# A change to a kernel

A Trainium2 kernel in raw Bass. Each change is traced through the code before it is run; then its result is given, and at the end why.

## The inputs

From the reference program:

~~~python
D_MODEL = 1024
BATCH = 1
SEQ = 512
DEPTH = 1
CHUNK = 64
N_PREV_CHUNKS = 8
BAND_CHUNKS = N_PREV_CHUNKS + 1
N_HEADS = 16
HEAD_DIM = 64
D_ATTN = N_HEADS * HEAD_DIM
D_CONV = D_MODEL
CONV_WIDTH = 3
MAX_REL = 256
D_FF = 4 * D_MODEL
N_BRANCHES = 2
EPS = 1e-6
NEG_INF = -1e30
DEPTH_2 = 2
F32 = jnp.float32
N_MIXERS = 4
GRID_W = 64
MEM_LEN = 256
NORM_EPS = 1e-6
ATT_HEADS = 16
ATT_KV_HEADS = 4
ATT_HEAD_DIM = D_MODEL // ATT_HEADS
ATT_Q_W = ATT_HEADS * ATT_HEAD_DIM
ATT_KV_W = ATT_KV_HEADS * ATT_HEAD_DIM
ROPE_THETA = 10000.0
WINDOW = 128
ATT_BLOCK = 128
NA_ROWS_MAX = 8
NA_COLS = 16
NA_QCOLS = 16
NA_KCOLS = NA_QCOLS + NA_COLS
X_HEADS = 4
X_HEAD_DIM = 128
X_W = X_HEADS * X_HEAD_DIM
HG_KEY_DIM = 128
HG_HEADS = D_MODEL // HG_KEY_DIM
HG_VAL_DIM = D_MODEL // HG_HEADS
HG_W = HG_HEADS * HG_KEY_DIM
HG_CHUNK = 16
SSM_INNER = 2 * D_MODEL
SSM_HEAD_DIM = 64
SSM_HEADS = SSM_INNER // SSM_HEAD_DIM
SSM_GROUPS = 8
SSM_HEADS_PER_GROUP = SSM_HEADS // SSM_GROUPS
def setup_inputs(seed=0):
    out = dict(first_inputs(seed))
    for name, value in second_inputs(seed + 1).items():
        if name != "x":
            out[name + "_2"] = value
    return out
def setup_inputs(seed=0):
    import zlib
    import numpy as np
    out = dict(_drawn_inputs(seed))
    spreads = {}
    factors = {'q_norm_g': 8.0,
     'k_norm_g': 8.0,
     'conv_b': 4.901,
     'b_gate': 8.0,
     'mem_norm_g_2': 4.602,
     'a_sink_2': 8.0,
     'b_lb_logits_2': 60.632,
     'ffn_conv_b_2': 4.283,
     'b_norm_g_2': 8.0}
    for name, (base, spread) in spreads.items():
        noise = np.random.default_rng([zlib.crc32(name.encode()), seed]).standard_normal(out[name].shape)
        drawn = base * np.exp(spread * noise) if base else spread * noise
        out[name] = jnp.asarray(drawn.astype(out[name].dtype))
    for name, factor in factors.items():
        out[name] = (out[name] * factor).astype(out[name].dtype)
    return out
~~~

## The kernel

This version passes the check below. Parts that the changes do not touch are left out, as marked.

~~~python
import itertools
from contextlib import ExitStack
import numpy as np
import concourse.bass as bass
from concourse import mybir
F32 = mybir.dt.float32
F32R = mybir.dt.float32r
ALU = mybir.AluOpType
ACT = mybir.ActivationFunctionType
P = 128
T = 512
D = 1024
DT = D // P
BLOCKS = T // P
# ... lines 15 to 17 left out
RING = 6
SLOT_TILES = 8
BANKS = 4
# ... lines 21 to 28 stand in the diff
X_HEADS = 4
FF2 = 2816 // P
HG_HEADS, HG_CHUNK = 8, 16
# ... lines 32 to 40 stand in the diff
    ("a_in", 16, 8), *[(name, BANKS, 8) for name in MEMORY], ("a_out", 8, 12), ("ffn_in0", 2 * FF2, 8), ("ffn_out0", 8, FF2),
    ("b_in", 44, 8), ("b_out", 8, 12), ("ffn_in1", 2 * FF2, 8), ("ffn_out1", 8, FF2),
# ... lines 43 to 60 left out
CONST_W = _at
# ... lines 62 to 68 left out
class Stage:
    def __init__(self, name, cbs, kt, first_slot, first_cb, prev):
        self.name, self.cbs, self.kt = name, cbs, kt
        self.first_slot, self.first_cb, self.prev = first_slot, first_cb, prev
        self.slots = cbs * kt // SLOT_TILES
        self.lead = name in LEAD
        self.free = None
    def made(self, c):
        if self.lead and c < BANKS:
            return self.first_slot + BANKS * self.kt // SLOT_TILES
        if self.kt % SLOT_TILES == 0:
# ... lines 80 to 92 stand in the diff
            if not extra:
                last[bank] = (st, c)
class Order:
    def __init__(self, eng, own):
        self.eng, self.own, self.count, self.last = eng, own, {}, None
    def wait(self):
        if self.last is not None:
            self.eng.wait_ge(*self.last)
    def __call__(self, ins, sem=None):
        sem = self.own if sem is None else sem
        ins.then_inc(sem, 1)
        self.count[sem] = self.count.get(sem, 0) + 1
        self.last = (sem, self.count[sem])
        return self.last
def f32(ap):
    return ap.bitcast(F32)
class Joined:
    def __init__(self, first, tiles, second):
        self.first, self.tiles, self.second = first, tiles, second
    def __getitem__(self, index):
# ... lines 113 to 122 stand in the diff
    prev = None
    for name, cbs, kt in STAGES:
# ... lines 125 to 130 left out
    with ExitStack() as ctx:
        def sem(name):
            return ctx.enter_context(nc.semaphore(name))
        KB = 1024
        base = (nc.sbuf_base + 63) // 64 * 64
        def sb(name, shape, offset, dtype=F32):
            return nc.alloc_sbuf_tensor_at(name, [P] + list(shape), dtype, offset=base + offset)
# ... lines 138 to 141 left out
        h_hi = sb("h_hi", [DT, T], 64 * KB, F32R)
        h_lo = sb("h_lo", [DT, T], 80 * KB, F32R)
        consts = sb("consts", [CONST_W], 96 * KB)
        at = 96 * KB + -(-4 * CONST_W // 32) * 32
# ... lines 146 to 149 left out
        small = {}
        for name, n in [("half_gate_b", 16), ("lower", 16), ("one_less", 16), ("less_one", 16), ("neg_sink", 16), ("neg_max", P_BUFS), ("row_sum", P_BUFS), ("sink_exp", P_BUFS), ("inv_sum", P_BUFS),
# ... lines 152 to 155 left out
            small[name] = sb(name, [n], at)
            at += -(-4 * n // 32) * 32
# ... lines 158 to 163 stand in the diff
        rstd_in = sb("rstd_in", [T], at)
        at += 2 * KB
        arena = at
        assert base + arena + 96 * KB <= nc.sbuf_usable_end, (base + arena + 96 * KB, nc.sbuf_usable_end)
        def ar(name, shape, kb, dtype=F32):
            return sb(name, shape, arena + int(kb * KB), dtype)
# ... lines 170 to 176 left out
        o_all = ar("o_all", [DT, T], 0)
# ... lines 178 to 181 left out
        y_hi = ar("y_hi", [DT, T], 16, F32R)
        v_feat = ar("v_feat", [2, T], 64)
# ... lines 184 to 190 stand in the diff
        u_tmp = ar("u_tmp", [2, T], 64)
        x0_hi, x0_lo = ar("x0_hi", [1, T], 88, F32R), ar("x0_lo", [1, T], 90, F32R)
        up_hi, up_lo = Joined(x0_hi, 1, h_hi[:, 1:, :]), Joined(x0_lo, 1, h_lo[:, 1:, :])
        mem = ar("mem", [DT, MEM], 80)
        mem_sq = ar("mem_sq", [DT // 2, 2 * MEM], 0)
        mem_k = [ar(f"mem_k{i}", [X_HEADS, MEM], 80 + 8 * i) for i in range(2)]
        mem_v = [ar(f"mem_v{i}", [MEM // P, X_HEADS * P], 84 + 8 * i) for i in range(2)]
        o2 = ar("o2", [12, T], 0)
        o_lo2 = ar("o_lo2", [12, T], 0, F32R)
        o_hi2 = ar("o_hi2", [12, T], 24, F32R)
        o_hi3 = Joined(ar("o_hi_x", [X_HEADS - 1, T], 84, F32R), X_HEADS - 1,
                       Joined(ar("o_hi_x3", [1, T], 24, F32R), 1, sb("o_hi_heads", [HG_HEADS, T], 80 * KB, F32R)))
        q_win = ar("q_win", [DT, T], 24)
# ... lines 204 to 211 stand in the diff
        hid_tmp = ar("hid_tmp", [FF2, T], 44)
        masks_f32 = ar("masks_f32", [MASK_W], 92)
# ... lines 214 to 230 left out
        def param(name, i=0):
            c = PARAM_COLS[name]
            return params[:, c + i:c + i + 1]
        acc = [ctx.enter_context(nc.psum_tensor(f"acc{i}", [P, T], F32)) for i in range(BANKS)]
        ps_s = [ctx.enter_context(nc.psum_tensor(f"ps_s{i}", [P, T], F32)) for i in range(2)]
        ps_t = ctx.enter_context(nc.psum_tensor("ps_t", [P, T], F32))
        ps_o = ctx.enter_context(nc.psum_tensor("ps_o", [P, T], F32))
# ... lines 238 to 242 left out
        mem_loaded = sem("mem_loaded")
# ... lines 244 to 250 left out
        slot_done = sem("slot_done")
# ... lines 252 to 258 stand in the diff
        forget_made = sem("forget_made")
        h_ready = sem("h_ready")
        x_hi_made = sem("x_hi_made")
# ... lines 262 to 293 left out
        s_ready = sem("s_ready")
        s_used = sem("s_used")
# ... lines 296 to 298 left out
        pt_made = sem("pt_made")
        pt_ready = sem("pt_ready")
        pv_done = sem("pv_done")
# ... lines 302 to 335 left out
        units1, units_win, units_x = [], [], [[], []]
        for pair in range(HEADS // 2):
            for t, parity in itertools.product(range(BLOCKS), range(2)):
                h, off = 2 * pair + parity, HEAD_DIM * parity
                cols, last = slice(t * P, (t + 1) * P), parity == 1 and t == BLOCKS - 1
                units1.append(Unit(
# ... lines 342 to 348 stand in the diff
                units_win.append(Unit(
# ... lines 350 to 356 stand in the diff
                    units_x[layer].append(Unit(
# ... lines 358 to 380 stand in the diff
            return (stages[TOKENS[before[-1] // BLOCKS]].free, before[-1] % BLOCKS + 1) if before else None
# ... lines 382 to 454 left out
        def _(pe):
# ... lines 456 to 462 left out
            def take_t(sem_, value):
                if t_free:
                    pe.wait_ge(*t_free[0])
                t_free[:] = [(sem_, value)]
            def three_passes(st, ps, s, t, x_hi, x_lo, k, cols, done=1):
# ... lines 468 to 470 left out
                mm = nc.tensor.matmul(ps, lo, x_hi[:, k, 0:cols], start=False, stop=(k == st.kt - 1))
                if t == SLOT_TILES - 1 and done:
                    mm.then_inc(slot_done, done)
            def bank_free(st, c):
                if st.before[c] is not None:
# ... lines 476 to 482 stand in the diff
            def products(st, c, x_hi, x_lo, ready=None):
# ... lines 484 to 492 left out
            def lead_step(st, k, x_hi, x_lo, cols=T, done=1):
                for c in range(BANKS):
                    tile = k * BANKS + c
                    if k == 0:
                        bank_free(st, c)
                    if tile % SLOT_TILES == 0:
                        pe.wait_ge(split_made, st.first_slot + tile // SLOT_TILES + 1)
                    three_passes(st, banks[st.banks[c]][:, 0:cols], (st.first_slot + tile // SLOT_TILES) % RING,
                                 tile % SLOT_TILES, x_hi, x_lo, k, cols, done)
# ... lines 502 to 522 left out
            def block_tiles(st, first, end, x_hi, x_lo, cols=T, done=1):
                for tile in range(first, end):
                    c, k = divmod(tile, st.kt)
                    if k == 0:
                        bank_free(st, c)
                    if tile % SLOT_TILES == 0:
                        pe.wait_ge(split_made, st.first_slot + tile // SLOT_TILES + 1)
                    three_passes(st, banks[st.banks[c]][:, 0:cols], (st.first_slot + tile // SLOT_TILES) % RING,
                                 tile % SLOT_TILES, x_hi, x_lo, k, cols, done)
# ... lines 532 to 554 left out
            def summed_norm(cols=T):
# ... lines 556 to 559 left out
                nc.tensor.matmul(ps_t[:, 0:cols], const("ones"), rstd_in[:, 0:cols], start=True, stop=True).then_inc(x_summed, 1)
# ... lines 561 to 563 left out
            def transpose_v(st, c, src, blocks=BLOCKS):
                n["v"] += 1
                take_t(v_ready, n["v"])
                pe.wait_ge(st.free, c + 1)
                for b in range(blocks):
                    mm = nc.tensor.transpose(ps_t[:, b * P:(b + 1) * P], src[:, b * P:(b + 1) * P], const("ident"))
                mm.then_inc(vt_done, 1)
            def scores(units, j):
# ... lines 572 to 587 stand in the diff
                    pe.wait_ge(pn_ready, u0 + 2 * j + 2)
                    for i in range(2):
                        src = p[:, (u0 + 2 * j + i) % P_BUFS, :]
                        for b in range(2):
                            cols = slice((2 * i + b) * P, (2 * i + b + 1) * P)
                            mm = nc.tensor.transpose(ps_t[:, cols], src[:, b * P:(b + 1) * P], const("ident"))
                    mm.then_inc(pt_made, 2)
                def turn(i):
                    u = units[i]
                    take_t(pt_ready, u0 + i + 1)
                    pe.wait_ge(pn_ready, u0 + i + 1)
# ... lines 599 to 601 left out
                    mm.then_inc(pt_made, 1)
                def weigh(j):
                    pair = units[2 * j:2 * j + 2]
                    out_free()
                    pe.wait_ge(pt_ready, u0 + 2 * j + 2)
                    if units is units1 and j == 0:
                        pe.wait_ge(stages["v1"].free, BLOCKS)
                    blocks, rows = pair[0].width // P, pair[0].v[0].shape[1]
                    order = [(b, i) for b in range(blocks) for i in range(2)]
# ... lines 611 to 638 stand in the diff
                st = stages[TOKENS[g]]
                for s in range(st.slots):
                    slot = st.first_slot + s
                    pe.wait_ge(split_made, slot + 1)
                    for b in range(BLOCKS):
# ... lines 644 to 649 stand in the diff
                                ready(k)
                            hi, lo = (w[:, slot % RING, BANKS * half:BANKS * (half + 1), :].rearrange("p t n -> p (t n)")
                                      for w in (w_hi, w_lo))
                            out_ = token_bank[i][:]
# ... lines 654 to 656 left out
                        if b == BLOCKS - 1:
                            mm.then_inc(slot_done, 1)
                        elif s == st.slots - 1:
                            mm.then_inc(tok_made, 1)
# ... lines 661 to 671 left out
            def turn_tokens(g, at):
                if at in (2, 4, 6, 8):
# ... lines 674 to 680 left out
                    mm.then_inc(qk_turned, 1)
            def first_scores(at):
                if at in (3, 7):
                    pe.wait_ge(qk_ready, 4 * BLOCKS)
                    pe.wait_ge(stages["v0"].free, BLOCKS)
                    scores(units1, at // 4)
            tokens(0, h_hi, h_lo, waits_for(h_ready, 0), first_sums)
            n["h"] += DT
            for g in range(1, 5):
                tokens(g, h_hi, h_lo, None, lambda at, g=g: turn_tokens(g - 1, at))
# ... lines 691 to 697 stand in the diff
                if c % 2 == 0:
# ... lines 699 to 701 left out
            looped(stages["out"], 4, h_hi, h_lo, ready=waits_for(m_ready, 0))
            for half in range(2):
                looped(stages[f"up{half}"], 4, up_hi, up_lo, ready=waits_for(h_ready, n["h"]), then=early_norm)
# ... lines 705 to 767 left out
            def both_norms(k):
                early_norm(k)
                if k == 6:
# ... lines 771 to 778 left out
                    mm.then_inc(x_summed, 1)
            lead(st, h_hi, h_lo, waits_for(h_ready, n["h"]), both_norms)
            n["h"] += DT
            for c in range(BANKS, XQ_FIRST):
                block_at(st, c, h_hi, h_lo)
# ... lines 784 to 792 stand in the diff
                    slot = st.first_slot + k // 2
                    if k == 0:
                        bank_free(st, b)
                    if k % 2 == 0 and b == 0:
# ... lines 797 to 829 stand in the diff
            n["h"] += DT
            attention(units_win + units_x[0], probs2, probs2_t, also)
            st = out_st
            pe.wait_ge(s_used, n["unit"])
# ... lines 834 to 863 left out
            block_tiles(st, first + DT // 2, first + 2 * DT, h_hi, h_lo)
# ... lines 865 to 871 stand in the diff
                def own(d, bank):
                    for b in range(BLOCKS):
                        cols = slice(b * P, (b + 1) * P)
                        mm = nc.tensor.matmul(bank[:, cols], grow[d][:, cols], qd[d][:, cols], start=True, stop=True)
                    mm.then_inc(hg_st, 1)
# ... lines 877 to 975 left out
        def _(act):
# ... lines 977 to 1016 left out
            def attention(units, p, p_t, also, between=None):
                u0 = n["unit"]
                def exps(i):
                    if i >= len(units):
                        return
                    u, b = units[i], (u0 + i) % P_BUFS
                    act.wait_ge(s_used, u0 + i + 1)
                    nc.scalar.activation(p[:, b, 0:u.width], p[:, b, 0:u.width], ACT.Exp, scale=-1.0,
                                         bias=small["neg_max"][:, b:b + 1],
                                         accum_out=small["row_sum"][:, b:b + 1]).then_inc(p_ready, 1)
                    if u.sink is not None:
                        nc.scalar.activation(small["sink_exp"][:, b:b + 1], u.sink[0], ACT.Exp,
                                             bias=small["neg_max"][:, b:b + 1]).then_inc(sink_ready, 1)
                    if u.last:
# ... lines 1031 to 1046 stand in the diff
                    h = units[i].heads_bias[0]
                    if h >= 2:
                        act.wait_ge(s_used, u0 + i - i % 2)
# ... lines 1050 to 1056 stand in the diff
                def out_of(j):
# ... lines 1058 to 1075 stand in the diff
            act.wait_ge(setup_done, 1)
            nc.scalar.activation(small["head_root"][:, 0:1], small["eps_d"][:], ACT.Square)
            for part, (first, end) in enumerate(zip(X_CUTS[:-1], X_CUTS[1:])):
# ... lines 1079 to 1081 left out
                for i in range(first, end):
                    nc.scalar.activation(h_hi[:, i, :], x_res[:, i, :], ACT.Copy, scale=param("norm1_g", i)).then_inc(x_hi_made, 1)
# ... lines 1084 to 1177 left out
            for i in range(10):
                src = q_win[:, i, :] if i < DT else k_win[:, i - DT, :]
                act.wait_ge(st.free, i + 1)
                if i >= 2:
                    act.wait_ge(rope_ready, i - 1)
                for a in range(0, P, quarter):
                    b = a + quarter if a % HEAD_DIM == 0 else a - quarter
# ... lines 1185 to 1202 stand in the diff
            gelus(0)
# ... lines 1204 to 1207 left out
            def head_act(h, j, func, done):
                if 0 <= h < HG_HEADS:
                    act.wait_ge(st.free, X_HEADS + 5 * h + j + 1)
# ... lines 1211 to 1320 left out
        def _(dve):
# ... lines 1322 to 1387 left out
            def take(st, c, dst):
                dve.wait_ge(slot_done, st.made(c))
                step.wait()
                step(nc.vector.tensor_copy(dst, banks[st.banks[c]][:]), st.free)
# ... lines 1392 to 1401 left out
            def scaled(st, c, dst, factor=None, rstd_of=rstd_in):
                cols = dst.shape[-1]
                dve.wait_ge(slot_done, st.made(c))
                step.wait()
                src, by = banks[st.banks[c]][:, 0:cols], rstd_of[:, 0:cols]
                if factor is None:
                    step(nc.vector.tensor_tensor(dst, src, by, ALU.mult), st.free)
                else:
                    step(nc.vector.scalar_tensor_tensor(dst, src, factor, by, ALU.mult, ALU.mult), st.free)
# ... lines 1411 to 1420 left out
            def attention(units, p, also):
                u0 = n["unit"]
                def top(i):
                    u, b = units[i], (u0 + i) % P_BUFS
                    dve.wait_ge(s_ready, u0 + i + 1)
                    if u.heads_bias is not None and u.heads_bias[1]:
                        h = u.heads_bias[0]
                        dve.wait_ge(bias_in[h % 2], 16 * (h // 2 + 1))
# ... lines 1429 to 1435 stand in the diff
                    if 2 * j >= len(units):
                        return
                    b = (u0 + 2 * j) % P_BUFS
                    total, inverse = small["row_sum"][:, b:b + 2], small["inv_sum"][:, b:b + 2]
                    dve.wait_ge(p_ready, u0 + 2 * j + 2)
                    if units[2 * j].sink is not None:
                        n["sink"] += 2
                        dve.wait_ge(sink_ready, n["sink"])
                        step(nc.vector.tensor_tensor(total, total, small["sink_exp"][:, b:b + 2], ALU.add))
                        step.wait()
                    step(nc.vector.reciprocal(inverse, total))
                    step.wait()
                    for i in range(2):
                        part = p[:, b + i, 0:units[2 * j + i].width]
                        step(nc.vector.tensor_scalar(part, part, inverse[:, i:i + 1], None, ALU.mult), pn_ready)
                def tops(j):
                    if 2 * j < len(units):
# ... lines 1453 to 1467 stand in the diff
            for dst, value in [("eps_d", EPS), ("eps_q", HEAD_DIM * EPS), ("eps_v", EPS)]:
# ... lines 1469 to 1471 left out
            for part, (first, end) in enumerate(zip(X_CUTS[:-1], X_CUTS[1:])):
                dve.wait_ge(x_loaded[part], 16)
                for i in range(first, end):
                    dve.wait_ge(x_hi_made, i + 1)
# ... lines 1476 to 1669 left out
            def split_out(i, o_hi, taken=None):
                if taken is not None:
                    dve.wait_ge(o_copied, taken)
                split(o2[:, i, :], o_hi[:, i, 0:T], o_lo2[:, i, :], o_ready)
# ... lines 1674 to 1705 left out
            def mem_rest(i):
# ... lines 1707 to 1731 stand in the diff
            conv_mlp(0, lambda i: param("norm_g", 32 + i))
# ... lines 1733 to 1952 left out
    conv = [win[24 + 8 * part + i] for i in range(DT) for part in (1, 2, 0)]
    proj = [blocks[w][i] for i in range(DT) for w in ("w_attn_proj", "w_conv_proj")]
    perm = [4 * (2 * (s // 8) + s % 2) + (s % 8) // 2 for s in range(HEADS)]
    cols = np.concatenate([np.arange(h * HEAD_DIM, (h + 1) * HEAD_DIM) for h in perm])
    a_in, a_out, b_out = a["a_w_in_2"][0], a["a_w_out_2"][0], a["b_w_out_2"][0]
    a_in = np.concatenate([a_in[:, cols], a_in[:, D:]], 1)
    a_out = np.concatenate([a_out[cols], a_out[D:]], 0)
    b_in = weight_tiles(a["b_w_in_2"][0]).reshape(-1, DT, P, P)
    b_in = [b_in[40 + i] for i in range(X_HEADS)] + [b_in[8 * part + h] for h in range(HG_HEADS) for part in range(5)]
# ... lines 1962 to 1969 left out
    at = 0
    for name, cbs, kt in STAGES:
# ... lines 1972 to 1976 left out
    pair = lambda g: np.concatenate([g, g])
# ... lines 1978 to 1997 left out
~~~

## The check

Each version is built for the chip and then run in the instruction-level simulator with its race detector on. The run must end, and the outputs must be finite and agree with the reference within bounds. A version can fail by a data race, a semaphore race, a deadlock, NaN or inf, wrong values, a read of memory that it has not written, or a refusal by the build. The simulator fills memory that was never written with NaN and refuses most reads of bytes that still belong to an earlier tile.

## Change 1, to the kernel above

~~~diff
--- before.py
+++ after.py
@@ -21,8 +21,8 @@
 HEADS, HEAD_DIM, CHUNK, MAX_REL = 16, 64, 64, 256
 FF1 = 4 * D
 HALF = FF1 // P // 2
-LOOK = 2
-P_BUFS = 2 * (LOOK + 1)
+TURN = 4
+P_BUFS = 2 * TURN
 EXT_W = 640
 MEM = 256
 KV_HEADS = 4
@@ -32,9 +32,11 @@
 CHUNKS = T // HG_CHUNK
 BLOCK_CHUNKS = P // HG_CHUNK
 TOKENS = ["q0", "q1", "k0", "k1", "v0", "v1"]
+PLACED = {"conv": [0, 1] * 12, "a_in": [0, 1, 2, 3] * 3 + [0, 1, 0, 1],
+          "memk0": [0, 1, 0, 1], "memv0": [0, 1], "memk1": [0, 1, 0, 1], "memv1": [0, 1]}
 WIDE = {"ffn_in0": (4, 5, 6), "ffn_in1": (4, 5, 6), "a_out": (4,), "b_in": (6, 5), "b_out": (4,)}
 MEMORY = ["memk0", "memv0", "memk1", "memv1"]
-LEAD = {*TOKENS, "up0", "memk0", "memv0", "memv1", "a_in", "a_out", "ffn_in0", "b_in", "b_out", "ffn_in1"}
+LEAD = {*TOKENS, "up0", "memv0", "memv1", "a_in", "a_out", "ffn_in0", "b_in", "b_out", "ffn_in1"}
 STAGES = [
     *[(name, BANKS, 8) for name in TOKENS], ("conv", 24, 8), ("gate", 16, 8), ("proj", 16, 8), ("out", 8, 8),
     ("up0", HALF, 8), ("down0", 8, HALF), ("up1", HALF, 8), ("down1", 8, HALF),
@@ -80,13 +82,14 @@
             return c * (self.kt // SLOT_TILES) + self.first_slot + self.kt // SLOT_TILES
         return self.first_slot + ((c + 1) * self.kt - 1) // SLOT_TILES + 1
 def place_accumulators(stages, names):
-    last, turn = {}, 0
+    last = {}
     for name in names:
         st = stages[name]
         st.banks, st.before = [], []
+        turn = 0
         for c in range(MEM // P if name.startswith("memv") else st.cbs):
             extra = BANKS <= c < BANKS + len(WIDE.get(name, ()))
-            bank = WIDE[name][c - BANKS] if extra else turn % BANKS
+            bank = WIDE[name][c - BANKS] if extra else PLACED[name][c] if name in PLACED else turn % BANKS
             turn += not extra
             st.banks.append(bank)
             st.before.append(None if extra else last.get(bank))
@@ -113,10 +116,10 @@
         _, k, cols = index
         return self.first[:, k, cols] if k < self.tiles else self.second[:, k - self.tiles, cols]
 class Unit:
-    def __init__(self, q, k, width, bias, scale, sink, v, out_part, out_cols, last, dst, heads_bias=None):
+    def __init__(self, q, k, width, bias, scale, sink, v, out_part, out_cols, last, dst, bank, at=0, heads_bias=None):
         self.q, self.k, self.width, self.bias, self.scale, self.sink = q, k, width, bias, scale, sink
         self.v, self.out_part, self.out_cols, self.last, self.dst = v, out_part, out_cols, last, dst
-        self.heads_bias = heads_bias
+        self.heads_bias, self.bank, self.at = heads_bias, bank, at
 def build(nc, stream, x_in, mem_in, consts_in, rope_in, params_in, masks_in, ext_in, out):
     stages = {}
     slot = cb = 0
@@ -158,6 +161,7 @@
         for i, name in enumerate(["zero", "k_g8", "eps_d", "eps_q", "eps_v", "root_warm"]):
             small[name] = small["columns"][:, i:i + 1]
         at = (at + 511) // 512 * 512
+        ROPE_AT = at
         rope = sb("rope", [2, T], at)
         ffn_tmp = sb("ffn_tmp", [2, T], at)
         at += 4 * KB
@@ -184,7 +188,7 @@
         qk_tok = ar("qk_tok", [2, T], 64)
         toeplitz = ar("toeplitz", [2, T], 76)
         probs = ar("probs", [P_BUFS, T], 80)
-        probs_t = ar("probs_t", [2, T], 92)
+        probs_t = ar("probs_t", [TURN, T], 64)
         gates = ar("gates", [2 * DT, T], 64)
         u_hi = ar("u_hi", [HALF, T], 0, F32R)
         u_lo = ar("u_lo", [HALF, T], 32, F32R)
@@ -204,8 +208,10 @@
         k_win = ar("k_win", [2, T], 40)
         v_win = ar("v_win", [BLOCKS, KV_HEADS * HEAD_DIM], 44)
         xq = ar("xq", [X_HEADS, T], 48)
-        probs2 = ar("probs2", [P_BUFS, T], 56)
-        probs2_t = ar("probs2_t", [2, T], 68)
+        probs2 = ar("probs2", [P_BUFS, 3 * P], 56)
+        probs2_t = ar("probs2_t", [TURN, 3 * P], 68)
+        mem_hi = ar("mem_hi", [DT, MEM], 16, F32R)
+        mem_lo = Joined(ar("mem_lo_first", [6, MEM], 74, F32R), 6, sb("mem_lo_last", [DT - 6, MEM], ROPE_AT, F32R))
         y_all = sb("y_all", [DT, T], 64 * KB)
         hid_hi = ar("hid_hi", [FF2, T], 0, F32R)
         hid_lo = ar("hid_lo", [FF2, T], 44, F32R)
@@ -252,7 +258,8 @@
         for s in stages.values():
             s.free = sem(f"free_{s.name}")
         place_accumulators(stages, [name for name, _, _ in STAGES if name not in TOKENS])
-        banks = [*acc, *ps_s, ps_o]
+        banks = [*acc, *ps_s, ps_o, ps_t]
+        SCORE_BANKS = [4, 5, 2, 3]
         dve_own = sem("dve_own")
         setup_done = sem("setup_done")
         setup_act = sem("setup_act")
@@ -342,7 +349,8 @@
                     q=qk[off:off + HEAD_DIM, pair, cols], k=qk[off:off + HEAD_DIM, DT + pair, 0:(t + 1) * P],
                     width=(t + 1) * P, bias=toeplitz[:, parity, T - (t + 1) * P:T], scale=1.0, sink=None,
                     v=[v_tok1[:, b, h * HEAD_DIM:(h + 1) * HEAD_DIM] for b in range(t + 1)],
-                    out_part=off, out_cols=(t * P, (t + 1) * P), last=last, dst=o_all[:, pair, :], heads_bias=(h, t == 0)))
+                    out_part=off, out_cols=(t * P, (t + 1) * P), last=last, dst=o_all[:, pair, :],
+                    bank=SCORE_BANKS[2 * (t % 2) + parity], heads_bias=(h, t == 0)))
                 kv = 2 * (h // 8) + parity
                 lo, hi = max(0, t - 1), min(BLOCKS, t + 2)
                 m = CONST_COLS["win_mask"] + (lo - t + 1) * P
@@ -350,7 +358,8 @@
                     q=q_win[off:off + HEAD_DIM, pair, cols], k=k_win[off:off + HEAD_DIM, kv // 2, lo * P:hi * P],
                     width=(hi - lo) * P, bias=consts[:, m:m + (hi - lo) * P], scale=1.0, sink=(param("sink", h), small["neg_sink"][:, h:h + 1]),
                     v=[v_win[:, b, kv * HEAD_DIM:(kv + 1) * HEAD_DIM] for b in range(lo, hi)],
-                    out_part=off, out_cols=(t * P, (t + 1) * P), last=last, dst=o2[:, pair, :]))
+                    out_part=off, out_cols=(t * P, (t + 1) * P), last=last, dst=o2[:, pair, :],
+                    bank=SCORE_BANKS[2 * (t % 2) + parity]))
         for layer in range(2):
             for h in range(X_HEADS):
                 for t in range(BLOCKS):
@@ -358,23 +367,30 @@
                         q=xq[:, h, t * P:(t + 1) * P], k=mem_k[layer][:, h, :], width=MEM, bias=small["zero"][:].to_broadcast([P, MEM]),
                         scale=float(P) ** -0.5, sink=None, v=[mem_v[layer][:, b, h * P:(h + 1) * P] for b in range(MEM // P)],
                         out_part=0, out_cols=(t * P, (t + 1) * P), last=t == BLOCKS - 1,
-                        dst=o2[:, h + (0 if layer else DT), :]))
+                        dst=o2[:, h + (0 if layer else DT), :], bank=SCORE_BANKS[t % 2], at=t // 2 * MEM))
         CONV_TILES = stages["conv"].cbs * DT // len(units1)
         conv_turn = lambda c: ((c + 1) * DT - 1) // CONV_TILES + 1
-        XQ_FIRST, XQ_TILES = 13, 3
-        xq_turn = lambda c: ((c - XQ_FIRST + 1) * DT - 1) // XQ_TILES + 1
-        MEM_INPUT = xq_turn(stages["a_in"].cbs - 1)
-        MEM_LEAD = [MEM_INPUT + 1 + k for k in range(DT)]
-        MEM_FIRST, MEM_UNITS = MEM_LEAD[-1] + 2, 37
-        mem_part = [("memv0", 12), ("memk1", 13), ("memv1", 12)]
-        mem_at = {name: MEM_FIRST + sum(units for _, units in mem_part[:i]) for i, (name, _) in enumerate(mem_part)}
-        mem_at["a_out"] = MEM_FIRST + sum(units for _, units in mem_part)
-        A_OUT_TURNS = [2, 3, 4, 5, 6, 7, 8, 9, 10, 12, 15]
+        XQ_FIRST = 13
         X_FIRST = len(units_win)
+        SIDE_TURNS = range(-2, X_FIRST - TURN)
+        side = [("a_in", i, 1.0) for i in range(XQ_FIRST * DT, stages["a_in"].cbs * DT)]
+        for layer in range(2):
+            side += [(f"memk{layer}", i, 0.53) for i in range(BANKS * DT)]
+            side += [(f"memv{layer}", i, 1.0) for i in range(DT * MEM // P)]
+        side_cost, side_at, side_end = 0.0, {}, {}
+        side_total = sum(cost for _, _, cost in side)
+        for name, i, cost in side:
+            turn_ = SIDE_TURNS[min(int(side_cost / side_total * len(SIDE_TURNS)), len(SIDE_TURNS) - 1)]
+            side_at.setdefault(turn_, []).append((name, i))
+            side_end[name, i] = turn_
+            side_cost += cost
+        side_done = lambda name, c: side_end[name, (c + 1) * DT - 1 if not name.startswith("memv") else DT * MEM // P - 1]
+        A_OUT_TURNS = [-2, -1, 1, 2, 3, 5, 6, 7, 9, 12, 15]
+        O_SPLIT_TURNS = [-4, -3, -2, -1, 0, 1, 2, 4, 6, 10, 14]
         B_IN_CUT = [19, 21, 23, *range(25, 5 * DT + 1)]
         HEAD_TILES = [0, 8, 18, 26, 36, 40]
         b_in_turn = lambda j: next(i for i, end in enumerate(B_IN_CUT) if end >= (j + 1) * DT)
-        TOKEN_BANKS = [0, 1, 2, 3, 4, 5, 6, 0, 1, 2, 3, 4, 5, 6, 0, 1, 2, 3, 4, 5, 0, 1, 2, 3]
+        TOKEN_BANKS = [0, 1, 2, 3, 4, 5, 6, 0, 1, 2, 3, 4, 5, 6, 0, 1, 2, 3, 4, 5, 7, 6, 0, 1]
         token_bank = [banks[i] for i in TOKEN_BANKS]
         def token_free(i):
             before = [j for j in range(i) if TOKEN_BANKS[j] == TOKEN_BANKS[i]]
@@ -476,7 +492,9 @@
                     before, i = st.before[c]
                     pe.wait_ge(before.free, i + 1)
                 elif st.name == "conv":
-                    pe.wait_ge(stages["v1"].free, c + 1)
+                    pe.wait_ge(stages["v1"].free, c + 3)
+                elif st.name == "gate":
+                    pe.wait_ge(s_used, n["unit"])
                 elif c == BANKS and st.name not in ("a_out", "b_out"):
                     pe.wait_ge(s_used, n["unit"])
                     out_free()
@@ -572,16 +590,17 @@
                 if 2 * j >= len(units):
                     return
                 pair, u0 = units[2 * j:2 * j + 2], n["unit"]
-                if u0 + 2 * j >= 2:
-                    pe.wait_ge(s_used, u0 + 2 * j)
+                before = u0 + max(0, 2 * j - 2)
+                if before:
+                    pe.wait_ge(s_used, before)
                 blocks = pair[0].width // P
                 for b in range(blocks):
                     cols = slice(b * P, (b + 1) * P)
-                    for i, u in enumerate(pair):
-                        mm = nc.tensor.matmul(ps_s[i][:, cols], u.q, u.k[:, cols], start=True, stop=True)
+                    for u in pair:
+                        mm = nc.tensor.matmul(banks[u.bank][:, u.at + b * P:u.at + (b + 1) * P], u.q, u.k[:, cols], start=True, stop=True)
                         if b == blocks - 1:
                             mm.then_inc(s_ready, 1)
-            def attention(units, p, p_t, also, begun=0):
+            def attention(units, p, p_t, also, begun=False):
                 u0 = n["unit"]
                 def turn_both(j):
                     take_t(pt_ready, u0 + 2 * j + 2)
@@ -611,28 +630,33 @@
                     for b, i in order if rows < P else sorted(order, key=lambda at: at[1]):
                         u = pair[i]
                         mm = nc.tensor.matmul(ps_o[u.out_part:u.out_part + rows, u.out_cols[0]:u.out_cols[1]], u.v[b],
-                                              p_t[:, (u0 + 2 * j + i) % 2, b * P:(b + 1) * P],
+                                              p_t[:, (u0 + 2 * j + i) % TURN, b * P:(b + 1) * P],
                                               start=(b == 0), stop=(b == blocks - 1))
                         if b == blocks - 1:
                             mm.then_inc(pv_done, 1)
                     if pair[1].last:
                         n["copied"] += 1
-                for j in range(begun, LOOK):
-                    scores(units, j)
-                    for work in also.get(j - LOOK, []):
+                if not begun:
+                    scores(units, 0)
+                    scores(units, 1)
+                for i in (-2, -1):
+                    for work in also.get(i, []):
                         work()
-                for j in range(len(units) // 2):
-                    scores(units, j + LOOK)
-                    if j:
-                        weigh(j - 1)
-                    both = units[2 * j].width == units[2 * j + 1].width == T // 2
-                    for i in (2 * j, 2 * j + 1):
-                        if both and i == 2 * j:
-                            turn_both(j)
+                for turn_ in range(len(units) // TURN):
+                    scores(units, 2 * turn_ + 2)
+                    scores(units, 2 * turn_ + 3)
+                    if turn_:
+                        weigh(2 * turn_ - 2)
+                        weigh(2 * turn_ - 1)
+                    for i in range(TURN * turn_, TURN * (turn_ + 1)):
+                        both = units[i - i % 2].width == units[i - i % 2 + 1].width == T // 2
+                        if both and i % 2 == 0:
+                            turn_both(i // 2)
                         elif not both:
                             turn(i)
                         for work in also.get(i, []):
                             work()
+                weigh(len(units) // 2 - 2)
                 weigh(len(units) // 2 - 1)
                 n["unit"] += len(units)
             def tokens(g, x_hi, x_lo, ready, then):
@@ -644,6 +668,8 @@
                         i, cols = g * BLOCKS + b, slice(b * P, (b + 1) * P)
                         if s == 0 and token_free(i) is not None:
                             pe.wait_ge(*token_free(i))
+                        if s == 0 and token_bank[i] is ps_t:
+                            take_t(st.free, b + 1)
                         for half in range(2):
                             k = 2 * s + half
                             if ready is not None and b == 0:
@@ -691,7 +717,7 @@
             tokens(5, h_hi, h_lo, None, first_scores)
             conv_st = stages["conv"]
             attention(units1, probs, probs_t, {
-                i: [lambda i=i: block_tiles(conv_st, CONV_TILES * i, CONV_TILES * (i + 1), h_hi, h_lo)] for i in range(len(units1))}, LOOK)
+                i: [lambda i=i: block_tiles(conv_st, CONV_TILES * i, CONV_TILES * (i + 1), h_hi, h_lo)] for i in range(len(units1))}, True)
             looped(stages["gate"], 4, h_hi, h_lo)
             st = stages["proj"]
             for c in range(st.cbs):
@@ -784,9 +810,7 @@
                 if 11 <= c <= 12:
                     transpose_v(st, c - 1, v_feat[:, (c - 1) % 2, :])
             pe.wait_ge(rope_ready, 10)
-            def mem_lead(k):
-                pe.wait_ge(h_ready, 3 * DT + k + 1)
-                lead_step(stages["memk0"], k, h_hi, h_lo, MEM)
+            pe.wait_ge(st.free, XQ_FIRST - 1)
             def mem_values(st, first, end):
                 for i in range(first, end):
                     k, b = divmod(i, MEM // P)
@@ -797,33 +821,34 @@
                         pe.wait_ge(split_made, slot + 1)
                     hi, lo = (w[:, slot % RING, BANKS * (k % 2):BANKS * (k % 2 + 1), :].rearrange("p t n -> p (t n)") for w in (w_hi, w_lo))
                     out_, cols = banks[st.banks[b]][:], slice(b * P, (b + 1) * P)
-                    nc.tensor.matmul(out_, h_hi[:, k, cols], hi, start=(k == 0), stop=False)
-                    nc.tensor.matmul(out_, h_lo[:, k, cols], hi, start=False, stop=False)
-                    mm = nc.tensor.matmul(out_, h_hi[:, k, cols], lo, start=False, stop=(k == st.kt - 1))
+                    nc.tensor.matmul(out_, mem_hi[:, k, cols], hi, start=(k == 0), stop=False)
+                    nc.tensor.matmul(out_, mem_lo[:, k, cols], hi, start=False, stop=False)
+                    mm = nc.tensor.matmul(out_, mem_hi[:, k, cols], lo, start=False, stop=(k == st.kt - 1))
                     if k % 2 and b == MEM // P - 1:
                         mm.then_inc(slot_done, 1)
-            also = {i: [] for i in range(-LOOK, len(units_win) + len(units_x[0]))}
-            xq_cut = list(range(XQ_FIRST * DT, (XQ_FIRST + 1) * DT + 4, XQ_TILES)) + list(range((XQ_FIRST + 1) * DT + 4, st.cbs * DT + 1, XQ_TILES - 1))
-            for i, (a, end) in enumerate(zip(xq_cut[:-1], xq_cut[1:])):
-                also[i - LOOK].append(lambda a=a, end=end: block_tiles(st, a, end, h_hi, h_lo))
-            for k in range(DT):
-                also[MEM_LEAD[k]].append(lambda k=k: mem_lead(k))
-            for name, units in mem_part:
-                steps = BANKS * DT if name == "memk1" else DT * MEM // P
-                for i in range(units):
-                    first, end = steps * i // units, steps * (i + 1) // units
-                    if name == "memk1":
-                        also[mem_at[name] + i].append(lambda first=first, end=end: block_tiles(stages["memk1"], first, end, h_hi, h_lo, MEM))
-                    else:
-                        also[mem_at[name] + i].append(lambda name=name, first=first, end=end: mem_values(stages[name], first, end))
+            also = {i: [] for i in range(-2, len(units_win) + len(units_x[0]))}
+            def side_step(name, i):
+                if name == "a_in":
+                    block_tiles(st, i, i + 1, h_hi, h_lo)
+                elif name.startswith("memv"):
+                    mem_values(stages[name], i, i + 1)
+                else:
+                    if name == "memk0" and i == 0:
+                        pe.wait_ge(h_ready, 4 * DT)
+                    block_tiles(stages[name], i, i + 1, mem_hi, mem_lo, MEM)
+            for turn_, steps in side_at.items():
+                for name, i in steps:
+                    also[turn_].append(lambda name=name, i=i: side_step(name, i))
             def mem_ready():
                 pe.wait_ge(stages["a_in"].free, stages["a_in"].cbs)
-                for name in MEMORY:
+                for name in ("memk0", "memv0"):
                     pe.wait_ge(stages[name].free, len(stages[name].banks))
-            also[X_FIRST - 2 * LOOK - 1].append(mem_ready)
+            also[X_FIRST - TURN - 1].append(mem_ready)
             out_st = stages["a_out"]
             def out_lead(k):
                 pe.wait_ge(o_ready, DT + k + 1)
+                if k == 0:
+                    pe.wait_ge(s_used, len(units1) + X_FIRST)
                 lead_step(out_st, k, o_hi2, o_lo2)
             for k, turn_ in enumerate(A_OUT_TURNS):
                 also[X_FIRST + turn_].append(lambda k=k: out_lead(k))
@@ -865,7 +890,7 @@
             block_tiles(st, first + 2 * DT, first + B_IN_CUT[0], h_hi, h_lo)
             pe.wait_ge(st.free, X_HEADS + 2)
             attention(units_x[1], probs2, probs2_t, {
-                i - LOOK: [lambda a=a, end=end: block_tiles(st, first + a, first + end, h_hi, h_lo)]
+                i - 2: [lambda a=a, end=end: block_tiles(st, first + a, first + end, h_hi, h_lo)]
                 for i, (a, end) in enumerate(zip(B_IN_CUT[:-1], B_IN_CUT[1:]))})
             def head_scores(h, part):
                 qd, grow = (hg_qd_f, hg_qd_b), (hg_grow_f, hg_grow_b)
@@ -1031,16 +1056,17 @@
                         load_bias(i + 1)
                         load_bias(i + 2)
                 def take(i):
-                    u, b = units[i], (u0 + i) % 2
+                    u, b = units[i], (u0 + i) % TURN
                     act.wait_ge(pt_made, u0 + i + 1)
-                    if u0 + i >= 2:
-                        act.wait_ge(pv_done, u0 + i // 2 * 2)
+                    if u0 + i >= TURN:
+                        act.wait_ge(pv_done, u0 + i // TURN * TURN)
                     nc.scalar.activation(p_t[:, b, 0:u.width], ps_t[:, 0:u.width], ACT.Copy).then_inc(pt_ready, 1)
                 def take_both(j):
+                    b = (u0 + 2 * j) % TURN
                     act.wait_ge(pt_made, u0 + 2 * j + 2)
-                    if u0 + j:
-                        act.wait_ge(pv_done, u0 + 2 * j)
-                    nc.scalar.activation(p_t[:, :, 0:T // 2], ps_t[:].rearrange("p (u n) -> p u n", u=2), ACT.Copy).then_inc(pt_ready, 2)
+                    if u0 + 2 * j >= TURN:
+                        act.wait_ge(pv_done, u0 + 2 * j // TURN * TURN)
+                    nc.scalar.activation(p_t[:, b:b + 2, 0:T // 2], ps_t[:].rearrange("p (u n) -> p u n", u=2), ACT.Copy).then_inc(pt_ready, 2)
                 def load_bias(i):
                     if i >= len(units) or units[i].heads_bias is None or not units[i].heads_bias[1]:
                         return
@@ -1050,7 +1076,7 @@
                     act.dma_start(toeplitz[:, h % 2, :], ext_in[h]).then_inc(bias_in[h % 2], 16)
                 for i in range(2):
                     load_bias(i)
-                for i in range(2 * LOOK):
+                for i in range(TURN):
                     exps(i)
                 if between is not None:
                     between()
@@ -1058,18 +1084,18 @@
                     if units[2 * j + 1].last:
                         act.wait_ge(pv_done, u0 + 2 * j + 2)
                         nc.scalar.activation(units[2 * j + 1].dst, ps_o[:], ACT.Copy).then_inc(o_copied, 1)
-                for j in range(len(units) // 2):
-                    both = units[2 * j].width == units[2 * j + 1].width == T // 2
-                    for i in (2 * j, 2 * j + 1):
-                        if both and i == 2 * j:
-                            take_both(j)
-                        elif not both:
-                            take(i)
-                        if j and i == 2 * j:
-                            out_of(j - 1)
-                        exps(i + 2 * LOOK)
-                        if i in also:
-                            also[i]()
+                for i in range(len(units)):
+                    both = units[i - i % 2].width == units[i - i % 2 + 1].width == T // 2
+                    if both and i % 2 == 0:
+                        take_both(i // 2)
+                    elif not both:
+                        take(i)
+                    if i and i % TURN == 0:
+                        out_of(i // 2 - 1)
+                    for later in [(4,), (4, 5), (5,), ()][i % TURN]:
+                        exps(i + later)
+                    if i in also:
+                        also[i]()
                 out_of(len(units) // 2 - 1)
                 n["unit"] += len(units)
             act.dma_start(params[:], params_in).then_inc(params_loaded, 16)
@@ -1185,18 +1211,17 @@
                     nc.scalar.activation(normed[a:a + quarter, i % 2, :], src[b:b + quarter, :], ACT.Copy,
                                          scale=-1.0 if b > a else 1.0).then_inc(rope_half, 1)
             def mem_halves(tiles):
-                act.wait_ge(st.free, st.cbs)
                 for i in tiles:
-                    nc.scalar.activation(h_hi[:, i, 0:MEM], mem[:, i, :], ACT.Copy, scale=param("mem_g", i)).then_inc(x_hi_made, 1)
+                    nc.scalar.activation(mem_hi[:, i, :], mem[:, i, :], ACT.Copy, scale=param("mem_g", i)).then_inc(x_hi_made, 1)
             def take_memory(layer):
                 st_ = stages[f"memv{layer}"]
                 act.wait_ge(slot_done, st_.first_slot + st_.slots)
                 for b in range(MEM // P):
                     nc.scalar.activation(mem_v[layer][:, b, :], banks[st_.banks[b]][:], ACT.Copy,
                                          scale=small["rstd_mem"][:, MEM + b:MEM + b + 1]).then_inc(st_.free, 1)
-            also = {MEM_INPUT + i // 2: lambda i=i: mem_halves([i, i + 1]) for i in range(0, DT, 2)}
-            also[mem_at["memk1"]] = lambda: take_memory(0)
-            also[mem_at["a_out"]] = lambda: take_memory(1)
+            also = {i // 2: lambda i=i: mem_halves([i, i + 1]) for i in range(0, DT, 2)}
+            for layer in range(2):
+                also[side_done(f"memv{layer}", 0) + 1] = lambda layer=layer: take_memory(layer)
             attention(units_win + units_x[0], probs2, probs2_t, also)
             post_norm(stages["a_out"])
             next_input(lambda i: param("norm_g", 16 + i))
@@ -1429,7 +1454,7 @@
                         dve.wait_ge(*step(nc.vector.memset(toeplitz[0:CHUNK, h % 2, T - CHUNK:T], NEG)))
                     if u0 + i >= P_BUFS:
                         dve.wait_ge(pt_made, u0 + i - P_BUFS + 1)
-                    step(nc.vector.tensor_tensor_reduce(p[:, b, 0:u.width], ps_s[(u0 + i) % 2][:, 0:u.width], u.bias, -u.scale,
+                    step(nc.vector.tensor_tensor_reduce(p[:, b, 0:u.width], banks[u.bank][:, u.at:u.at + u.width], u.bias, -u.scale,
                                                         3e38 if u.sink is None else u.sink[1], ALU.add, ALU.min,
                                                         small["neg_max"][:, b:b + 1]), s_used)
                 def scales(j):
@@ -1453,15 +1478,17 @@
                         top(2 * j)
                         top(2 * j + 1)
                 step.wait()
-                for j in range(LOOK):
-                    tops(j)
+                tops(0)
+                tops(1)
                 scales(0)
-                for j in range(len(units) // 2):
-                    tops(j + LOOK)
-                    for work in also.get(2 * j, []):
-                        work()
-                    scales(j + 1)
-                    for work in also.get(2 * j + 1, []):
+                scales(1)
+                for i in range(len(units)):
+                    pair = (i // TURN + 1) * 2 + i % 2
+                    if i % TURN < 2:
+                        tops(pair)
+                    else:
+                        scales(pair)
+                    for work in also.get(i, []):
                         work()
                 n["unit"] += len(units)
                 n["o"] += sum(u.last for u in units)
@@ -1707,25 +1734,21 @@
                 n["x_hi"] += 1
                 dve.wait_ge(x_hi_made, n["x_hi"])
                 step.wait()
-                step(nc.vector.scalar_tensor_tensor(h_lo[:, i, 0:MEM], mem[:, i, :], param("mem_g", i), f32(h_hi[:, i, 0:MEM]),
+                step(nc.vector.scalar_tensor_tensor(mem_lo[:, i, :], mem[:, i, :], param("mem_g", i), f32(mem_hi[:, i, :]),
                                                     ALU.mult, ALU.subtract), h_ready)
             also = {i: [] for i in range(len(units_win) + len(units_x[0]))}
+            also[0].append(lambda: dve.wait_ge(mem_loaded, 16))
+            for i in range(DT):
+                also[i // 2].append(lambda i=i: mem_rest(i))
             for c in range(XQ_FIRST, st.cbs):
-                also[xq_turn(c)].append(lambda c=c: scaled(st, c, xq[:, c - 12, :]))
-            also[MEM_INPUT].append(lambda: dve.wait_ge(mem_loaded, 16))
-            for i in range(DT):
-                also[MEM_INPUT + i // 2].append(lambda i=i: mem_rest(i))
-            for layer, at in enumerate((MEM_FIRST - 1, mem_at["memk1"])):
+                also[side_done("a_in", c) + 1].append(lambda c=c: scaled(st, c, xq[:, c - 12, :]))
+            for layer in range(2):
                 for c in range(BANKS):
-                    turn_ = at + c // 2 if layer == 0 else at + next(
-                        i for i in range(13) if BANKS * DT * (i + 1) // 13 >= (c + 1) * DT) + 1
-                    also[turn_].append(lambda layer=layer, c=c: scaled(stages[f"memk{layer}"], c, mem_k[layer][:, c, :],
-                                                                       rstd_of=small["rstd_mem"]))
+                    also[side_done(f"memk{layer}", c) + 1].append(
+                        lambda layer=layer, c=c: scaled(stages[f"memk{layer}"], c, mem_k[layer][:, c, :], rstd_of=small["rstd_mem"]))
             first_o = n["o"]
-            for i in range(DT):
-                also[X_FIRST + i].append(lambda i=i: split_out(i, o_hi2, first_o + i + 1))
-            for j in range(X_HEADS - 1):
-                also[X_FIRST + max(DT, BLOCKS * (j + 1) + 1)].append(lambda j=j: split_out(DT + j, o_hi2, first_o + DT + j + 1))
+            for i, turn_ in enumerate(O_SPLIT_TURNS):
+                also[X_FIRST + turn_].append(lambda i=i: split_out(i, o_hi2, first_o + i + 1))
             attention(units_win + units_x[0], probs2, also)
             split_out(DT + X_HEADS - 1, o_hi2, n["o"])
             mixer_out(0)
~~~

### Trace

1. Hunks in order.
- `LOOK` becomes `TURN = 4`, and `P_BUFS` goes from 6 to 8.
- `PLACED` fixes the banks of conv, a_in and the memory stages. `memk0` leaves `LEAD`, and `turn` restarts for each stage.
- `Unit` gains `bank` and `at`. `ROPE_AT` is new. `probs_t`, `probs2`, `probs2_t`, `mem_hi` and `mem_lo` are placed anew.
- `banks` gains `ps_t` as 7, with `SCORE_BANKS = [4, 5, 2, 3]`. Cross units use `SCORE_BANKS[t % 2]` and `at=t // 2 * MEM`.
- The side schedule, out turns, split turns and `TOKEN_BANKS` are new.
- PE: `bank_free`, `scores`, `attention`, `weigh`, `tokens` and the side steps change. ACT: `take`, `take_both`, the exps order and the memory halves change. DVE: `top`, the tops/scales order and the memory scaling change.

2. Space. `probs` is 8*2 KB = 16 KB at 80, ending at 96. `probs_t` is 8 KB at 64..72, below toeplitz at 76. `probs2` is 8*1.5 = 12 KB at 56..68, `probs2_t` 6 KB at 68..74, `mem_lo_first` 6 KB at 74..80, and `mem` starts at 80. `mem_hi` is 8 KB at 16..24, and q_win starts at 24. The P_BUFS columns round to 32 bytes with 6 or 8 entries. Nothing shown grows past 96 KB. Some names in the arena are left out and cannot be compared.

3. Does `probs_t` trample `qk_tok` (64..68)? ACT writes it after `pt_made`, which PE raises after its earlier transposes out of `qk_tok`; matmuls complete in program order. That reuse is ordered.

4. Tokens. v1 is i = 20..23 on banks 7, 6, 0, 1. Conv c=0 takes bank 0 and waits `v1.free` 3; c=1 takes bank 1 and waits 4. These match i = 22 and 23. Token 20 sits in `ps_t`, and `take_t(st.free, b + 1)` both waits for the former reader and registers v1.free 1 for the next transpose. First scores use 4, 5, then 2, 3, last held by v0, whose `free` reaches BLOCKS first. `ps_o` (token 21) is covered by the v1.free wait in `weigh(0)`.

5. Conv on two banks: c needs c-2 free. Conv c=2 starts at tile 16, turn 5, while `conv_turn(0)` is 3; c=4 starts at turn 10, while `conv_turn(2)` is 8. The DVE lines that consume conv are left out. Gate c=2, 3 have no `before`, so they take the new `s_used` 64 wait, covering score banks 2 and 3.

6. Window and first attention scores. Pair j shares banks with pair j-2. `before = u0 + max(0, 2 * j - 2)`: for j=2 it is u0+2, covering pair 0; for j=31 it is u0+60, covering pair 29. Neighbouring pairs sit on 4, 5 and 2, 3, so PE writing pair j+1 while DVE reads pair j touches separate banks. Before window units, `pe.wait_ge(st.free, XQ_FIRST - 1)` gives 12, covering c=10, 11 on banks 2 and 3.

7. `p_t` ring: unit i reuses the buffer of i-4. ACT waits `pv_done` u0 + 4*(i//4), and PE runs `weigh(2*turn_-2)` and `weigh(2*turn_-1)` before those transposes. At i=8 the wait is 8, and weigh(2) and weigh(3) supply it. `last` pairs are odd, so `out_of(i // 2 - 1)` at multiples of four meets each. DVE reuse of p waits `pt_made` for unit i-8.

8. Side schedule. The total is 24 + 2*32.96 = 89.92 over 62 turns.
- a_in ends at turn 13; memk0 runs 14..25, with DVE scaling c=3 at 26. memv0 starts at PE turn 26 and may wait for memk0.free 4. DVE turn 26 first does scales(14), whose exps 28, 29 come at ACT 24, 25. No cycle.
- memv0 ends at turn 36 and ACT takes it at 37. memk1 starts at PE 37 after `turn(37)`, so ACT can pass. Its exps(42) needs tops(21) at DVE 37, supplied by scores(21) at PE turn group 9.
- memv1 tile 0 falls at 48 and needs memk1 c=2, evacuated at 46. Tile 1 at 49 needs c=3, evacuated at DVE 49 after tops(27), which PE issued at group 12. All can advance.

9. Memory halves. `mem_k[0]` overlays `mem`, but the DVE scaling comes after all `mem_rest`, which wait for ACT's halves. PE waits h_ready 4*DT once, which all eight lows satisfy. `mem_hi` overlays o2 tiles 8..11, first copied for cross head 0, after the side work ended at turn 59. `mem_lo_last` overlays rope; the attention part follows `rope_ready` 10.

10. Out splits. Split 7 at DVE 68 needs out_of(31) at ACT 64. Split 8 at 70 needs out_of(33) at ACT 68, and PE uses it at 73. Split 10 at 78 needs ACT 76 and is used at 79. Each lies behind its supplier. `out_lead(0)` waits s_used 64+64 = 128, so window readers have left banks 2 and 3 before a_out enters them.

11. Cross units. t=0 is bank 4 at 0, t=1 bank 5 at 0, t=2 bank 4 at 256, t=3 bank 5 at 256. Does the j-2 wait still protect the bank? Pair 32 (units 64, 65) writes banks 4, 5 columns 0..255. Pair 33 (units 66, 67) writes banks 4, 5 columns 256..511, after `s_used` 64 + 64 = 128, which covers only pairs through 31. PE issues `scores(units, 2 * turn_ + 2)` and `+ 3` back to back at turn_ 15. On `s_ready` for unit 64, DVE runs `tensor_tensor_reduce` on `banks[u.bank][:, u.at:u.at + u.width]`, bank 4 columns 0..255, while PE may write bank 4 columns 256..511. No wait lies between them.

12. Are disjoint columns enough? The bytes differ, so overwriting is not the question. The Trainium skill's page "PSUM — Partial Sum Buffer" states that TensorE writing and VectorE reading one bank and quadrant at once collide even at disjoint columns, and that readers mostly get wrong data. Both accesses cover all 128 partitions. Before the change, `s_used` u0+2j held PE until the preceding pair was read; now that wait is weaker.

13. The second cross attention repeats it: u0 = 144, scores(0) waits 144, scores(1) also waits only 144, and DVE reads pair 0 in banks 4 and 5 meanwhile. Middle trip j=36/37 has the same form. The b_in blocks in `turn % BANKS` banks stay outside 4 and 5.

14. Weighing. Schedule, rings, counts and reuse close where lines are printed. What stays open is the cross-unit score bank shared by a PE write and a DVE read with no order. The overlap is very likely, since PE proceeds at once. The values would still be right if a check compared only bytes; that keeps a pass possible. The forecast is a PSUM bank conflict, first met around units 64 to 67.

Verdict before the run: it fails with a data race (chance of passing: 42 in 100).

### Result

The version failed with a data race.

~~~text
PsumBankConflict: PSUM bank conflict (core 0): DVE READ(ps_s0) and the earlier PE WRITE(ps_s0) both use PSUM bank 4, partitions 0-31, and nothing orders them: the earlier instruction is PE instruction #5339 and engine DVE is only synchronized with PE instructions through #5335.
Prior Instruction I-9082 :  PE Matmult out=[dt.float32@ps_s0_set+384:[[512, 128], [1, 128]]] in=[dt.float32@mem_k0_109_set+128:[[1024, 128], [1, 128]], dt.float32@xq_122_set+256:[[2048, 128], [1, 128]]] start_tensor_calc=True stop_tensor_calc=True tile_size=(128, 128) tile_position=(0, 0)  update:S[s_ready]++1
Current Instruction I-19589 : DVE TENSOR_TENSOR_REDUCE_ADD_MIN wait:S[pt_made]>=121 out=[dt.float32@probs2_123_set:[[3072, 128], [1, 256]], dt.float32@neg_max_63_set:[[8, 128], [1, 1]]] in=[dt.float32@ps_s0_set:[[512, 128], [1, 256]], dt.float32@columns_78_set:[[6, 128], [0, 256]], 300000000000000000000000000000000000000, -0.08838834764831845] isa_opcode=174 verify=True op_name=TENSOR_TENSOR_REDUCE_ADD_MIN rd1_en=True subdim=0 shape=CustomDveShape.TTSS imm2=0.0 row=1 perf_max=0 stateful=False 
~~~

## Trying a fix

Steps 11 and 12 found it: DVE's read is cross unit 128 (`pt_made` 121), and PE #5339 writes `ps_s0` +384, unit 130's second block. Neighbouring pairs need separate banks, but a_out occupies 2 and 3; so each pair takes one, and DVE waits for both units.

~~~diff
--- before.py
+++ after.py
@@ -368,5 +368,5 @@
                         scale=float(P) ** -0.5, sink=None, v=[mem_v[layer][:, b, h * P:(h + 1) * P] for b in range(MEM // P)],
                         out_part=0, out_cols=(t * P, (t + 1) * P), last=t == BLOCKS - 1,
-                        dst=o2[:, h + (0 if layer else DT), :], bank=SCORE_BANKS[t % 2], at=t // 2 * MEM))
+                        dst=o2[:, h + (0 if layer else DT), :], bank=SCORE_BANKS[t // 2], at=t % 2 * MEM))
         CONV_TILES = stages["conv"].cbs * DT // len(units1)
         conv_turn = lambda c: ((c + 1) * DT - 1) // CONV_TILES + 1
@@ -1448,5 +1448,5 @@
                 def top(i):
                     u, b = units[i], (u0 + i) % P_BUFS
-                    dve.wait_ge(s_ready, u0 + i + 1)
+                    dve.wait_ge(s_ready, u0 + i - i % 2 + 2)
                     if u.heads_bias is not None and u.heads_bias[1]:
                         h = u.heads_bias[0]
~~~

Cross pairs alternate banks 4 and 5, so the existing `s_used` wait for pair j-2 orders each bank's reuse. The even unit's read now waits for the pair's last matmul; PE issues both units without a wait between them, so no cycle arises. First cross pairs follow window pairs 30 and 31, both covered. The main risk is a second fault in a_out's early steps, the second cross attention or left-out code, which this one hid. Chance of passing: 73 in 100.

The patched version passed the check.

The run confirms that one bank per cross pair, with DVE waiting for both units, orders the bank accesses; the patched version was not run on a chip. The fault is cured, with more order than needed: the wait also binds the window and first attention pairs, whose two units have separate banks, and gives up DVE's read of the even unit while PE finishes the odd one. Neither hunk was run alone.

## Why change 1 failed

The deciding rule is the Trainium skill's, from "PSUM — Partial Sum Buffer": a TensorE write and a VectorE read in one bank and quadrant collide even at disjoint columns, with error 1004 and mostly wrong reads. On a chip the run would end with that error and likely wrong scores if the accesses overlap (not run).

The old kernel's `s_used` wait for `u0 + 2 * j` protected `ps_s[i]`.

The trace in hindsight. Steps 11 and 12 decided it, with the missing order, banks and columns as the message shows. Recounts agree: 89.92 over 62 turns, memv0 from turn 26 and memv1 from 48, splits 7, 8 and 10 at 68, 70 and 78, and u0 = 144 for the second attention.

Step 14's doubt whether only bytes are compared is settled: the checker tracks banks. Step 13's repeat in the second attention is absent from the patched version, since both layers use the repaired lines. Step 2 left part of the arena unchecked, and step 5 did not see the lines that consume conv. The message reached neither, and the patched version passed with both unchanged.

To carry over. When a PSUM score ring is deepened and its reuse wait relaxed to two pairs back, list the bank of each unit for every kind of unit, and check that PE never writes a bank, at any column, in a 32-partition quadrant of it that DVE may still be reading.
